# A change to a kernel

A Trainium2 kernel in raw Bass. Each change is traced through the code before it is run; then its result is given, and at the end why.

## The inputs

From the reference program:

~~~python
D_MODEL = 1024
BATCH = 1
SEQ = 256
DEPTH = 2
N_HEADS = 16
HEAD_DIM = D_MODEL // N_HEADS
D_FF = 4 * D_MODEL
N_A_LAYERS = DEPTH // 2
N_B_LAYERS = DEPTH - N_A_LAYERS
MOBA_BLOCK = 256
MOBA_TOPK = 3
MOBA_Q_CHUNK = 16
FOX_Q_BLOCK = 128
RMS_EPS = 1e-6
NEG_INF = -1e30
DEPTH_2 = 1
EXPAND = 2
D_MIX = EXPAND * D_MODEL
D_SSD = D_MIX // 2
D_MLA = D_MIX - D_SSD
SSD_HEAD_DIM = 64
SSD_HEADS = D_SSD // SSD_HEAD_DIM
SSD_GROUPS = 2
SSD_HPG = SSD_HEADS // SSD_GROUPS
SSD_STATE = 128
CONV_WIDTH = 4
CHUNK = 128
MLA_HEADS = 8
QK_NOPE = 64
QK_ROPE = 32
QK_DIM = QK_NOPE + QK_ROPE
V_HEAD = D_MLA // MLA_HEADS
Q_LORA = 384
KV_LORA = 256
ROPE_THETA = 10000.0
Q_BLOCK = 128
D_FF_2 = 2816
N_MOD = 9
EPS = 1e-6
D_CONV = D_SSD + 2 * SSD_GROUPS * SSD_STATE
IN_WIDTHS = (D_SSD, D_SSD, SSD_GROUPS * SSD_STATE, SSD_GROUPS * SSD_STATE,
             SSD_HEADS, Q_LORA, KV_LORA, QK_ROPE)
D_IN_PROJ = sum(IN_WIDTHS)
IN_SPLITS = tuple(int(v) for v in np.cumsum(IN_WIDTHS)[:-1])
def setup_inputs(seed=0):
    out = dict(first_inputs(seed))
    for name, value in second_inputs(seed + 1).items():
        if name != "x":
            out[name + "_2"] = value
    return out
def setup_inputs(seed=0):
    import zlib
    import numpy as np
    out = dict(_drawn_inputs(seed))
    spreads = {}
    factors = {'attn_norm': 8.0,
     'kv_norm': 8.0,
     'mlp_norm': 3.275,
     'final_norm': 2.708,
     'conv_b_2': 7.442,
     'd_skip_2': 7.442,
     'ssd_norm_w_2': 3.302,
     'q_norm_w_2': 8.0,
     'kv_norm_w_2': 3.142,
     'mla_norm_w_2': 3.257,
     'norm_ffn2_2': 3.438}
    for name, (base, spread) in spreads.items():
        noise = np.random.default_rng([zlib.crc32(name.encode()), seed]).standard_normal(out[name].shape)
        drawn = base * np.exp(spread * noise) if base else spread * noise
        out[name] = __import__('jax').numpy.asarray(drawn.astype(out[name].dtype))
    for name, factor in factors.items():
        out[name] = (out[name] * factor).astype(out[name].dtype)
    return out
~~~

## The kernel

This version passes the check below. Parts that the changes do not touch are left out, as marked.

~~~python
import itertools
from contextlib import ExitStack
import numpy as np
import concourse.bass as bass
from concourse import mybir
ALU = mybir.AluOpType
ACT = mybir.ActivationFunctionType
AX_X = mybir.AxisListType.X
F32 = mybir.dt.float32
F32R = mybir.dt.float32r
I32 = mybir.dt.int32
U32 = mybir.dt.uint32
P = 128
S = 256
# ... lines 15 to 21 left out
HM = 8
QK = 96
NOPE = 64
ROPE = 32
VH = 128
QL = 384
KVL = 256
# ... lines 29 to 33 left out
TAILW = 16 + QL + KVL + ROPE
DT0, CQ0, CKV0, KR0 = 0, 16, 16 + QL, 16 + QL + KVL
UNIT = 2048
AW = UNIT // CT
RING = 3
# ... lines 39 to 50 left out
N_FFN = 3 * F2 // AW
U_TAIL = U_FFN1 + N_FFN
U_X = [U_TAIL + k for k in (4, 5, 6, 9, 11, 13)]
U_UQ = U_TAIL + 7
U_KV = [U_TAIL + 10, U_TAIL + 12]
U_Z = U_TAIL + 14
# ... lines 57 to 61 left out
CHUNK0 = {"mlp0": 0, "mlp1": CH1, "ffn1": 2 * CH1, "ffn2": 2 * CH1 + CH2}
MLP_BODY = 3
FFN_BODY = 2
X_BANK = [4, 5, 6, 4, 5, 4]
STAGES = ["attn0", "o0", "mlp0", "kv", "q", "o1", "mlp1", "ffn1", "mix", "lat", "mla", "ssd", "ffn2"]
PAIRS = {s: 3 if s == "lat" else 4 for s in STAGES}
PAIR0 = {s: sum(PAIRS[r] for r in STAGES[:i]) for i, s in enumerate(STAGES)}
TR_STAGES = [s for s in STAGES if s not in ("q", "o0", "o1")]
TR0 = {s: sum(PAIRS[r] for r in TR_STAGES[:i]) for i, s in enumerate(TR_STAGES)}
TR0["q"] = TR0["kv"]
# ... lines 72 to 78 stand in the diff
PART = {"ffn1": 0, "mix": 1, "ffn2": 2, "out": 3}
ROWS_A = [("attn_norm", 16), ("mlp_norm", 16), ("kv_norm", 8), ("norm_ffn1_2", 8), ("norm_mix_2", 8),
          ("norm_ffn2_2", 8), ("ssd_norm_w_2", 8), ("mla_norm_w_2", 8), ("q_norm_w_2", 3), ("kv_norm_w_2", 2),
          ("c_2", 8), ("conv_b_2", 12)]
ROWS_B = [("b_ada_2", 72), ("conv_w_2", 48)]
COL_A = {n: sum(k for _, k in ROWS_A[:i]) for i, (n, _) in enumerate(ROWS_A)}
COL_B = {n: sum(k for _, k in ROWS_B[:i]) for i, (n, _) in enumerate(ROWS_B)}
NA = sum(k for _, k in ROWS_A)
NB = sum(k for _, k in ROWS_B)
# ... lines 88 to 91 left out
def build(nc, t_in, out):
    g = t_in
    with ExitStack() as ctx:
# ... lines 95 to 98 left out
        raw = sb("raw", [P, RING, UNIT])
        whi = sb("whi", [P, RING, UNIT], F32R)
# ... lines 101 to 142 left out
        ps = ctx.enter_context(nc.psum_tensor("ps", [P, 8, 512], F32))
# ... lines 144 to 161 left out
        tail = st[:, 4096:4096 + TT * TAILW].rearrange("p (t n) -> p t n", t=TT)
# ... lines 163 to 186 left out
        w_landed = [sem(f"w_landed{r}") for r in range(RING)]
        w_hi = sem("w_hi")
        w_lo = sem("w_lo")
        w_used = sem("w_used")
# ... lines 191 to 220 left out
        in_hi = sem("in_hi")
        tile_hi = sem("tile_hi")
        tile_ready = sem("tile_ready")
        in_ready = sem("in_ready")
# ... lines 225 to 339 left out
        def slot(n):
            return n % RING
        def w_view(buf, s, kn, n):
            return buf[:, s, 0:kn * n].rearrange("p (c n) -> p c n", c=kn)
        def bank(b, n=512):
# ... lines 345 to 377 left out
        def load_rows(eng, tbl, names, row0):
            for name, k in names:
                v = g[name]
                src = {1: lambda: v.rearrange("(r n) -> r n", n=P),
# ... lines 382 to 384 left out
                eng.dma_start(rows[row0[name]:row0[name] + k, tbl, :], src).then_inc(landed_, 16)
        block = ctx.enter_context(nc.Block())
        @block.sync
        def _(sp):
            for t in range(TT):
                sp.dma_start(x[:, t], g["x"][0, t * P:(t + 1) * P, :]).then_inc(x_landed[t], 16)
            def load(n, s, src, land=None):
# ... lines 392 to 394 left out
                sp.dma_start(w_view(raw, s, kn, w), src).then_inc(w_landed[s], 16)
# ... lines 396 to 435 left out
            def attention(n0, wq, wk, k0, wv, v0):
                for m, u in enumerate(QK_POS):
# ... lines 438 to 440 left out
                    if n0 + u == 0:
                        sp.dma_start(w_view(raw, 0, CT, AW)[:, 0:4], w[:, 0:4, col:col + AW]).then_inc(first_landed, 16)
                        sp.dma_start(w_view(raw, 0, CT, AW)[:, 4:8], w[:, 4:8, col:col + AW]).then_inc(w_landed[0], 16)
# ... lines 444 to 471 left out
            d_units(U_OUT, wout, CT, 4, slice(0, D))
            d_units(U_OUT + 4, wout, 0, 4, slice(0, D))
# ... lines 474 to 481 left out
        def _(pool):
# ... lines 483 to 504 left out
            one = slice(DH, DH + 1)
# ... lines 506 to 536 left out
        def _(act):
            A = nc.scalar
            done = [0]
            def split(n, s, size=UNIT):
                act.wait_ge(w_landed[s], landed(n, s))
                if not isinstance(n, int) or n >= RING:
                    act.wait_ge(w_used, used(n))
                A.activation(whi[:, s, 0:size], raw[:, s, 0:size], ACT.Copy).then_inc(w_hi, 1)
            def landed(n, s):
                if isinstance(n, int):
                    return 16 * (n // RING + 1)
                b, i = n
                return i * 32 + 16 * (b // RING + 1)
            def used(n):
                if isinstance(n, int):
                    return n - RING + 1
                b, i = n
                return i * 6 + (b - RING + 1)
            def splits(upto):
                while done[0] <= upto:
                    split(done[0], slot(done[0]), unit_size(done[0]))
                    done[0] += 1
            def up_split(n):
                s, half = slot(n), UNIT // 2
                act.wait_ge(w_landed[s], landed(n, s))
                act.wait_ge(w_used, used(n))
                A.activation(whi[:, s, 0:half], raw[:, s, 0:half], ACT.Copy).then_inc(up_hi, 1)
                A.activation(whi[:, s, half:UNIT], raw[:, s, half:UNIT], ACT.Copy).then_inc(w_hi, 1)
                done[0] += 1
# ... lines 566 to 572 left out
            def gained(stage_name, dst, gain, shift=None, npairs=4, bank_of=TBANK, ntiles=CT, first=0):
                for j in range(first, npairs):
                    act.wait_ge(tr_done, TR0[stage_name] + j + 1)
                    if stage_name == "q":
                        act.wait_ge(in_ready, PAIR0["kv"] + j + 1)
                    n = min(2, ntiles - 2 * j)
                    for q in range(n):
                        c = 2 * j + q
                        n0 = P if stage_name == "mix" and j == 0 else 0
# ... lines 582 to 587 stand in the diff
                            ins = A.activation(tmp2[:, j % 2, q * S + n0:(q + 1) * S], src, ACT.Identity, scale=gain(c),
                                               bias=shift(c))
                            if c == 0 and stage_name in TILE:
                                ins.then_inc(tile_hi, 1)
                    ins.then_inc(in_hi, 1)
            def scale_rows(idx):
                act.wait_ge(r_ready, idx + 1)
                A.activation(xn[:, 1], x[:, 1], ACT.Copy, scale=newt[:, 2, 1:2]).then_inc(xn1_done, 1)
            def gate_copy(k, factor):
                act.wait_ge(gate_ps, k + 1)
                A.activation(gB[:], banks(0, D), ACT.Copy, scale=factor).then_inc(gate_done, 1)
            def part_squares(b, t):
                for v in range(2):
                    cols = slice(512 * v, 512 * v + 512)
# ... lines 602 to 614 left out
            def half_gained(gain, shift):
                act.wait_ge(half_tr, 1)
                for c in range(2):
                    ins = A.activation(tmp2[:, 0, c * S:c * S + P], ps[:, TBANK[0], c * S:c * S + P], ACT.Identity,
                                       scale=gain(c), bias=shift(c))
                ins.then_inc(half_hi, 1)
            def part_square(b, t, v):
                cols = slice(512 * v, 512 * v + 512)
# ... lines 623 to 639 stand in the diff
                                 scale=newt[:, 2, t:t + 1]).then_inc(xn_act, 1)
            def plain(h0, j, dst):
                act.wait_ge(pv_done, h0 + 4 * (j + 1))
                A.activation(dst, by_c(bank(4 + j % 2)), ACT.Copy).then_inc(in_hi, 1)
            def head_exp(hg, h, src, scale):
                act.wait_ge(maxed, hg + 1)
                if h >= 2:
                    act.wait_ge(p_tr, hg - 1)
                b = h % 2
                A.activation(pb[:, b, 0:P], src(b)[:, 0:P], ACT.Exp, bias=nmx[:, b, 0:1], scale=scale,
                             accum_out=rs[:, 0, h:h + 1])
                A.activation(pb[:, b, P:SEG], src(b)[:, P:SEG], ACT.Exp, bias=nmx[:, b, 1:2], scale=scale,
                             accum_out=rs[:, 1, h:h + 1]).then_inc(exped, 1)
            def p_copy(hg, h):
# ... lines 654 to 656 left out
                A.activation(pt[:, h % 2], bank(2 + h % 2, SEG), ACT.Copy).then_inc(p_copied, 1)
            def w_copy(hg, h):
# ... lines 659 to 661 left out
                A.activation(pt4[:, h % 4], bank(2 + h % 2, SEG), ACT.Copy).then_inc(p_copied, 1)
# ... lines 663 to 668 left out
            def conv_tap0(u):
                act.wait_ge(w_used, U_X[u] + 1)
# ... lines 671 to 681 left out
            def kv_copy(half):
                act.wait_ge(w_used, U_KV[half] + 1)
                src = banks(0, 768).rearrange("p (h n) -> p h n", h=4)
                A.activation(ktok[:, 0].rearrange("p (h n) -> p h n", h=HM)[:, 4 * half:4 * half + 4, 0:NOPE],
                             src[:, :, 0:NOPE], ACT.Copy)
                A.activation(vm[:, 0].rearrange("p (h n) -> p h n", h=HM)[:, 4 * half:4 * half + 4],
                             src[:, :, NOPE:192], ACT.Copy).then_inc(mq_tok, 1)
# ... lines 689 to 705 left out
            def tok_copy(idx, b0, dst):
                act.wait_ge(w_used, TOK_END[idx])
                act.wait_ge(r_ready, idx + 1)
                A.activation(dst, banks(b0, dst.shape[1]), ACT.Copy, scale=newt[:, 2, 0:1]).then_inc(tok_copied, 1)
            def chunk(cs, used_units, b, silu, buf):
                cs1 = cs + 1
                act.wait_ge(w_used, used_units)
# ... lines 713 to 715 left out
                if silu:
                    A.activation(hr, bank(b), ACT.Silu).then_inc(gated, 1)
                    act.wait_ge(h_sq, cs1)
                    A.activation(hh[:, buf].rearrange("p c n -> p (c n)"), hs, ACT.Copy).then_inc(h_hi, 1)
# ... lines 720 to 723 left out
            def gated_chunk(cs, k, gate_used, buf):
                act.wait_ge(w_used, gate_used)
                A.activation(by_c(g_low), both(6, 1), ACT.Copy).then_inc(g_copied, 1)
                act.wait_ge(g_sum, k)
                A.activation(hr, g_full, ACT.Silu).then_inc(gated, 1)
                act.wait_ge(w_used, gate_used + 1)
                A.activation(by_c(u_low), both(4, 1), ACT.Copy).then_inc(u_copied, 1)
                act.wait_ge(h_sq, cs + 1)
                A.activation(hh[:, buf].rearrange("p c n -> p (c n)"), hs, ACT.Copy).then_inc(h_hi, 1)
            def plain_chunk(cs, k, used_units, buf):
                act.wait_ge(w_used, used_units)
                A.activation(by_c(p_low), both(5, 1), ACT.Copy).then_inc(p_copied_low, 1)
# ... lines 736 to 743 left out
                A.activation(hh[:, buf].rearrange("p c n -> p (c n)"), hs, ACT.Copy).then_inc(h_hi, 1)
            def mlp(n0, c0):
                k0 = 0 if n0 == U_MLP0 else CH1 - 2
                def body(i):
                    for j in range(MLP_BODY):
                        used = up_end(n0, i, j, 2, MLP_BODY)
                        if isinstance(i, int) and j == 0:
                            chunk(c0, used, 4, False, 0)
                        else:
                            plain_chunk(i * MLP_BODY + (c0 + j), i * MLP_BODY + (k0 + j - 1), used, j)
# ... lines 754 to 759 left out
                done[0] = n0 + N_MLP
# ... lines 761 to 798 left out
            A.activation(whi[:, 0, 0:1024], raw[:, 0, 0:1024], ACT.Copy).then_inc(first_hi, 1)
            gained("attn0", ah, col(vA, COL_A, "attn_norm"), first=2)
            act.wait_ge(w_landed[0], 16)
            A.activation(whi[:, 0, 1024:UNIT], raw[:, 0, 1024:UNIT], ACT.Copy).then_inc(w_hi, 1)
# ... lines 803 to 818 left out
            A.activation(wfh[:], wf[:], ACT.Copy).then_inc(wf_hi, 1)
# ... lines 820 to 854 left out
            act.wait_ge(w_used, TOK_END[2])
            A.activation(tail[:, 0], banks(0, TAILW), ACT.Copy).then_inc(tail_act, 1)
# ... lines 857 to 880 left out
            act.wait_ge(w_used, U_UQ + 2)
            A.activation(qtok[:, 0], banks(0, 768), ACT.Copy).then_inc(mq_tok, 1)
# ... lines 883 to 898 left out
            A.activation(xs[:, 0], banks(0, D), ACT.Copy).then_inc(xs_tok, 1)
            conv_silu(5)
            splits(U_Z + 3)
            act.wait_ge(w_used, U_Z + 2)
            A.activation(z[:, :, 0:512], ps[:, 6:8], ACT.Silu).then_inc(z_done, 1)
            act.wait_ge(mqk_T, 2)
            for b in range(4):
                ins = A.activation(qTm[0:QK, 2 * b:2 * b + 2], ps[0:QK, b].rearrange("p (h n) -> p h n", h=2), ACT.Copy)
# ... lines 907 to 909 left out
            for k, (lo, hi) in enumerate(O_PARTS):
                if k:
                    act.wait_ge(mla_sq, k)
                for t in range(TT):
                    act.wait_ge(o_ready, 2 * k + t + 1)
                    ins = A.activation(sq_scratch[:, t, 0:(hi - lo) * VH], xn[:, t, lo * VH:hi * VH], ACT.Square,
# ... lines 916 to 918 left out
            A.activation(rowc[0:H], rowf[0:H], ACT.Copy).then_inc(crow_hi, 1)
            act.wait_ge(r_ready, 3)
            A.activation(xn[:, 1], xn[:, 1], ACT.Copy, scale=newt[:, 2, 1:2]).then_inc(mla_act, 1)
            act.wait_ge(ac_done, 1)
            for h in range(H):
# ... lines 924 to 929 left out
                if 1 <= h <= 4:
                    gained("mla", bh, col(vA, COL_A, "mla_norm_w_2"), first=h - 1, npairs=h, bank_of=MLA_BANK)
# ... lines 932 to 943 left out
            part_norm(PART["ffn2"])
            gained("ffn2", ah, *mod(2), bank_of=FFN_BANK)
            up_split(U_FFN2 + 1)
            gate_copy(2, 0.5)
            swiglu(U_FFN2, CHUNK0["ffn2"])
            root_table()
            for t in range(TT):
                part_squares(PART["out"], t)
                root(PART["out"], t)
                act.wait_ge(r_part, 2 * PART["out"] + t + 1)
                act.wait_ge(pre_out, t + 1)
                A.activation(x[:, t, 0:512], hs if t == 0 else hr, ACT.Copy, scale=newt[:, 2, t:t + 1]).then_inc(out_act, 1)
# ... lines 956 to 958 left out
        def _(dve):
            V = nc.vector
            n = [0]
            done = [0]
# ... lines 963 to 966 left out
            def split(u, s, size=UNIT):
                if isinstance(u, int):
                    dve.wait_ge(w_hi, u + 1)
                else:
                    dve.wait_ge(w_hi, u[1] * 6 + (u[0] + 1))
                V.tensor_tensor(wlo[:, s, 0:size], raw[:, s, 0:size], whi[:, s, 0:size].bitcast(F32),
                                ALU.subtract).then_inc(w_lo, 1)
            def splits(upto):
                while done[0] <= upto:
                    split(done[0], slot(done[0]), unit_size(done[0]))
                    done[0] += 1
            def up_split(u, k):
                s, half = slot(u), UNIT // 2
                dve.wait_ge(up_hi, k)
                V.tensor_tensor(wlo[:, s, 0:half], raw[:, s, 0:half], whi[:, s, 0:half].bitcast(F32),
                                ALU.subtract).then_inc(up_lo, 1)
                dve.wait_ge(w_hi, u + 1)
                V.tensor_tensor(wlo[:, s, half:UNIT], raw[:, s, half:UNIT], whi[:, s, half:UNIT].bitcast(F32),
                                ALU.subtract).then_inc(w_lo, 1)
                done[0] += 1
# ... lines 987 to 1011 left out
                link(V.tensor_copy(rB, ps[:, 3, S:2 * S]))
            def norm(j):
                dve.wait_ge(sq_done, 2 * j + 2)
                r = rstd(2, D, r_ready)
                V.tensor_scalar(xn[:, 0], x[:, 0], r[:, 0:1], None, ALU.mult).then_inc(xn_done, 1)
            def flat(a):
                return a.rearrange("p c n -> p (c n)")
# ... lines 1019 to 1043 stand in the diff
                return V.tensor_tensor(lo[:, c], src, hi[:, c].bitcast(F32), ALU.subtract)
            def half_split(t):
                tt = slice(t * P, t * P + P)
                v = tmp2[:, 0].rearrange("p (c n) -> p c n", c=2)[:, :, tt]
                link(V.tensor_copy(ah[:, 0:2, tt], v))
                return V.tensor_tensor(al[:, 0:2, tt], v, ah[:, 0:2, tt].bitcast(F32), ALU.subtract)
            def plain(stage_name, j, hi, lo):
                dve.wait_ge(in_hi, PAIR0[stage_name] + j + 1)
                V.tensor_tensor(lo, by_c(bank(4 + j % 2)), hi.bitcast(F32), ALU.subtract).then_inc(in_ready, 1)
            def qk_copy(n0, m):
                dve.wait_ge(w_used, n0 + QK_POS[m] + 1)
# ... lines 1055 to 1059 left out
            def tok_copy(idx, b0, dst):
                dve.wait_ge(w_used, TOK_END[idx])
                V.tensor_scalar(dst, banks(b0 + 2, dst.shape[1]), newt[:, 2, 1:2], None, ALU.mult).then_inc(tok_copied2, 1)
            def head_max(hg, h, src, scale):
                b = h % 2
                V.tensor_tensor_reduce(src[:, 0:P], src[:, 0:P], maskv[:, P:S], 1.0, LOWEST, ALU.add, ALU.max, mx[:, b, 0:1])
                link(V.tensor_tensor_reduce(src[:, P:SEG], src[:, P:SEG], maskv[:], 1.0, LOWEST, ALU.add, ALU.max,
# ... lines 1067 to 1070 left out
            def o_part(h0, lo, hi):
                dve.wait_ge(exped, h0 + hi)
                link(V.reciprocal(rinv[:, :, lo:hi], rs[:, :, lo:hi]))
                dve.wait_ge(pv_done, h0 + hi)
                half, n = lo // (HM // 2), (hi - lo) * VH
                src = lambda t: ps[:, 7, t * VH:t * VH + VH] if hi == HM else ps[:, 6 - 2 * half + t, 0:n]
                for t in range(TT):
                    V.tensor_tensor(xn[:, t, lo * VH:hi * VH].rearrange("p (h n) -> p h n", n=VH),
                                    src(t).rearrange("p (h n) -> p h n", n=VH),
                                    rinv[:, t, lo:hi].unsqueeze(2).to_broadcast([P, hi - lo, VH]),
# ... lines 1081 to 1136 left out
            def residual_wait(idx, t):
                if t == 0:
                    dve.wait_ge(half_done, HALF0[idx] + 1)
                else:
                    dve.wait_ge(w_used, RES_END[idx])
            def part_wait(idx, t, v):
                if t == TT - 1 and v == 1:
                    dve.wait_ge(w_used, RES_END[idx])
                else:
                    dve.wait_ge(half_done, HALF0[idx] + 2 * t + v + 1)
            def residual(idx, t, v):
                if t == 0:
                    dve.wait_ge(half_done, HALF0[idx] + v + 1)
                else:
                    dve.wait_ge(w_used, RES_END[idx] - 1 + v)
                xv = x[:, t, v * 512:v * 512 + 512]
                V.tensor_tensor(xv, xv, bank(WO_BANK[t][v]), ALU.add).then_inc(x_ready if v else x_half, 1)
            def residual_entry(idx, stage_name, gain):
                for t, v in ((0, 0), (0, 1), (1, 0)):
                    residual(idx, t, v)
                gained(stage_name, ah, al, gain, npairs=2, bank_of=O_BANK)
                residual(idx, 1, 1)
                gained(stage_name, ah, al, gain, first=2, bank_of=O_BANK)
# ... lines 1160 to 1264 left out
            def chunk(cs, b, silu, buf):
# ... lines 1266 to 1274 left out
                V.tensor_tensor(flat(hl[:, buf]), hs, flat(hh[:, buf]).bitcast(F32), ALU.subtract).then_inc(h_ready, 1)
            def gated_chunk(cs, k, buf):
# ... lines 1277 to 1286 left out
                V.tensor_tensor(flat(hl[:, buf]), hs, flat(hh[:, buf]).bitcast(F32), ALU.subtract).then_inc(h_ready, 1)
            def mlp(n0, c0, b0, nb):
                k0 = 0 if n0 == U_MLP0 else CH1 - 2
                def first_body():
                    chunk(c0, 4, False, 0)
                    s, half = slot(n0 + 2), UNIT // 2
                    dve.wait_ge(w_hi, n0 + 3)
                    V.tensor_tensor(wlo[:, s, 0:half], raw[:, s, 0:half], whi[:, s, 0:half].bitcast(F32),
                                    ALU.subtract).then_inc(down_lo, 1)
                    V.tensor_tensor(wlo[:, s, half:UNIT], raw[:, s, half:UNIT], whi[:, s, half:UNIT].bitcast(F32),
                                    ALU.subtract).then_inc(w_lo, 1)
                    split(n0 + 3, slot(n0 + 3))
                    k = 0
                    for j in range(1, MLP_BODY):
# ... lines 1301 to 1307 left out
                        V.tensor_tensor(flat(hl[:, j]), hs, flat(hh[:, j]).bitcast(F32), ALU.subtract).then_inc(h_ready, 1)
# ... lines 1309 to 1316 left out
                def body(i, with_ada=True):
                    k = 0
                    late = isinstance(i, int) and i == 1
                    for j in range(MLP_BODY):
# ... lines 1321 to 1330 left out
                        V.tensor_tensor(flat(hl[:, j]), hs, flat(hh[:, j]).bitcast(F32), ALU.subtract).then_inc(h_ready, 1)
# ... lines 1332 to 1414 left out
            def rows_lo(k):
                dve.wait_ge(crow_hi, k)
                V.tensor_tensor(rowc[32:32 + H], rowf[0:H], rowc[0:H].bitcast(F32), ALU.subtract).then_inc(crow_done, 1)
# ... lines 1418 to 1427 left out
            V.tensor_tensor(wlo[:, 0, 0:1024], raw[:, 0, 0:1024], whi[:, 0, 0:1024].bitcast(F32),
                            ALU.subtract).then_inc(first_lo, 1)
            gained("attn0", ah, al, gcol("attn_norm"), first=2)
            dve.wait_ge(w_hi, 1)
            V.tensor_tensor(wlo[:, 0, 1024:UNIT], raw[:, 0, 1024:UNIT], whi[:, 0, 1024:UNIT].bitcast(F32),
                            ALU.subtract).then_inc(w_lo, 1)
# ... lines 1434 to 1450 left out
            V.tensor_tensor(wfl[:], wf[:], wfh[:].bitcast(F32), ALU.subtract).then_inc(wf_done, 1)
# ... lines 1452 to 1474 left out
            V.scalar_tensor_tensor(sm[:, 5], sm[:, 0], 0.0, sm[:, 4], ALU.min, ALU.subtract).then_inc(lf_done, 1)
# ... lines 1476 to 1504 left out
            dve.wait_ge(w_used, TOK_END[2])
            V.tensor_copy(tail[:, 1], banks(2, TAILW)).then_inc(tail_dve, 1)
# ... lines 1507 to 1528 left out
            dve.wait_ge(w_used, U_UQ + 2)
# ... lines 1530 to 1548 left out
            def kv_copy(half):
                dve.wait_ge(w_used, U_KV[half] + 1)
                src = banks(2, 768).rearrange("p (h n) -> p h n", h=4)
                V.tensor_copy(kt4[:, 1, 4 * half:4 * half + 4, 0:NOPE], src[:, :, 0:NOPE])
                V.tensor_copy(vm[:, 1].rearrange("p (h n) -> p h n", h=HM)[:, 4 * half:4 * half + 4],
                              src[:, :, NOPE:192]).then_inc(mq_tok2, 1)
# ... lines 1555 to 1622 left out
            dve.wait_ge(w_used, U_Z + 4)
# ... lines 1624 to 1667 left out
            dve.wait_ge(x_part, 4 * PART["out"] + 1)
# ... lines 1669 to 1673 left out
            dve.wait_ge(x_part, 4 * PART["out"] + 3)
# ... lines 1675 to 1678 left out
        def _(pe):
# ... lines 1680 to 1685 left out
            def a_unit(n, s, b, xh, xl, stage_name=None):
# ... lines 1687 to 1689 left out
                for c0 in range(0, CT, step):
                    if stage_name == "attn0" and c0 == 0:
                        pe.wait_ge(first_hi, 1)
                    else:
                        pe.wait_ge(w_hi, n + 1)
                    for c in range(c0, c0 + step):
                        if stage_name and c % 2 == 0:
                            pe.wait_ge(in_ready, PAIR0[stage_name] + c // 2 + 1)
# ... lines 1698 to 1709 left out
                ins.then_inc(w_used, 1)
            def entry_unit(n, s, b, xh, xl, stage_name, tile=None, within=None):
                unit_wait(n)
                wh, wl = w_view(whi, s, CT, AW), w_view(wlo, s, CT, AW)
                for c in range(CT):
                    if c == 0 and tile is not None:
                        pe.wait_ge(tile_ready, tile + 1)
                    elif c % 2 == 0 or (c == 1 and tile is not None):
                        pe.wait_ge(in_ready, PAIR0[stage_name] + c // 2 + 1)
# ... lines 1719 to 1726 left out
                ins.then_inc(w_used, 1)
            def up_unit(n, s, b, k):
                wh, wl = w_view(whi, s, CT, AW), w_view(wlo, s, CT, AW)
                for c in range(CT):
                    if c == 0:
                        pe.wait_ge(up_lo, k)
                    elif c == 4:
# ... lines 1734 to 1740 left out
                ins.then_inc(w_used, 1)
            def half_unit(n, s, b, xh, xl, m, stage_name=None):
                unit_wait(n)
                wh, wl = w_view(whi, s, CT, AW), w_view(wlo, s, CT, AW)
# ... lines 1745 to 1750 left out
                if m == AW // P - 1:
                    ins.then_inc(w_used, 1)
            def last_d_unit(n, s, xh, xl, c0):
                unit_wait(n)
                wh, wl = w_view(whi, s, 2, D), w_view(wlo, s, 2, D)
                for t in range(TT):
                    tt = slice(t * P, (t + 1) * P)
# ... lines 1758 to 1762 left out
                    ins.then_inc(half_done if t == 0 else w_used, 1)
            def last_pair(first, last, ready):
                units = (first, last)
                def part(u, t, v, k, row):
                    n, s, xh, xl, c0 = units[u]
                    a_ = (xh, xh, xl)[row][:, c0 + k, t * P:(t + 1) * P]
                    w_ = w_view((whi, wlo, whi)[row], s, 2, D)[:, k, v * 512:v * 512 + 512]
# ... lines 1770 to 1782 left out
                for v in range(2):
                    for u in range(2):
                        for k, row in rows_:
                            ins = part(u, 1, v, k, row)
                        if v == 1:
                            ins.then_inc(w_used, 1)
                        elif u == 1:
                            ins.then_inc(half_done, 1)
            def d_unit(n, s, b0, kn, width, xh, xl, c0, first, last, stage_name=None, per_t=2, halves=None):
                if halves is None:
                    unit_wait(n)
                wh, wl = w_view(whi, s, kn, width), w_view(wlo, s, kn, width)
                for k in range(kn):
# ... lines 1796 to 1801 left out
                    if stage_name and c % 2 == 0:
                        pe.wait_ge(in_ready, PAIR0[stage_name] + c // 2 + 1)
                    for t in range(TT):
                        tt = slice(t * P, (t + 1) * P)
# ... lines 1806 to 1813 left out
                ins.then_inc(w_used, 1)
# ... lines 1815 to 1818 left out
            def transposes(src, ready, bank_of=TBANK, ntiles=CT, before=None):
                for t in range(TT):
                    if isinstance(ready[t], tuple):
                        pe.wait_ge(*ready[t])
                    for c in range(ntiles):
# ... lines 1824 to 1827 left out
                        o = ps[:, bank_of[c // 2], (c % 2) * S + t * P:(c % 2) * S + (t + 1) * P]
                        ins = T.transpose(o, src[:, t, c * P:(c + 1) * P], ident[:])
                        if t == TT - 1 and (c % 2 == 1 or c == ntiles - 1):
                            ins.then_inc(tr_done, 1)
            def raw_T(j, before=None, bank_of=TBANK):
                transposes(x, [{0: (x_half, TT * (j - 1) + t + 1), 4: (x_ready, 2 * (j - 1) + t + 1)}
                               for t in range(TT)], bank_of, before=before)
            def r_rows(k):
                pe.wait_ge(rdiag_done, k + 1)
                T.matmul(ps[:, 3, S:2 * S], cum[:, P:S], rdiag.rearrange("p t n -> p (t n)"), start=True,
# ... lines 1838 to 1844 stand in the diff
                transposes(xn, [(xn_act, 2 * b + 1), {0: (xn_dve, b + 1), 4: (xn_act, 2 * b + 2)}], FFN_BANK)
            def mla_heads(h0):
                def weights_T(h):
                    pe.wait_ge(exped, h0 + h + 1)
                    if h >= 2:
                        pe.wait_ge(p_copied, h0 + h - 1)
                    for k in range(3):
                        ins = T.transpose(ps[:, 2 + h % 2, k * P:(k + 1) * P], pb[:, h % 2, k * P:(k + 1) * P], ident[:])
                    ins.then_inc(p_tr, 1)
                def values(h):
# ... lines 1855 to 1858 left out
                    elif hc == 0:
                        pe.wait_ge(z_raw, 1)
                    cols = slice(hc * VH, (hc + 1) * VH)
# ... lines 1862 to 1877 left out
            def wo_part(n, t, v, c, first, last):
                wh, wl = w_view(whi, slot(n), 4, 512), w_view(wlo, slot(n), 4, 512)
                tt = slice(t * P, (t + 1) * P)
# ... lines 1881 to 1885 left out
            def block_heads(n0, h0, att, stage_name, qh, ql):
# ... lines 1887 to 1892 left out
                def weights_T(h):
# ... lines 1894 to 1896 left out
                    elif h == 0:
# ... lines 1898 to 1901 left out
                def values(h):
                    pe.wait_ge(p_copied, h0 + h + 2)
                    if h >= 8 and h % 4 == 0:
                        pe.wait_ge(in_ready, PAIR0[stage_name] + h // 4 - 1)
# ... lines 1906 to 1927 left out
                for h in range(H):
# ... lines 1929 to 1932 left out
                    elif h < WOVEN:
# ... lines 1934 to 1936 left out
                    else:
                        if h == WOVEN:
                            weights_T(h)
                            unit_wait(n0 + 12)
                            pe.wait_ge(in_ready, PAIR0[stage_name] + 1)
# ... lines 1942 to 1944 left out
                        for c, t in FIRST_WO[h - WOVEN]:
                            if c % 2 == 0 and t == 0:
                                pe.wait_ge(in_ready, PAIR0[stage_name] + c // 2 + 1)
                            ins = wo_part(n0 + 12, t, 0, c, c == 0, False)
                        if h == H - 1:
                            ins.then_inc(w_used, 1)
# ... lines 1951 to 2000 left out
            def wo_units(n0, stage_name, j):
# ... lines 2002 to 2005 left out
                ins.then_inc(w_used, 1)
                for t in range(TT):
                    for v in range(2):
# ... lines 2009 to 2012 left out
                        for c in range(4, 8):
                            if t == 0 and v == 0 and c % 2 == 0:
                                pe.wait_ge(in_ready, PAIR0[stage_name] + c // 2 + 1)
                            ins = wo_part(n0 + 2 + v, t, v, c, False, c == 7)
                        ins.then_inc(half_done if t == 0 else w_used, 1)
            def wide_unit(n, s, b):
                unit_wait(n)
                wh, wl = w_view(whi, s, CT, AW), w_view(wlo, s, CT, AW)
# ... lines 2021 to 2027 left out
                ins.then_inc(w_used, 1)
# ... lines 2029 to 2066 left out
            def swiglu(n0, c0, stage_name, gates):
# ... lines 2068 to 2097 left out
                entry_unit(n0, slot(n0), 4, ah, al, stage_name, TILE[stage_name])
                up_unit(n0 + 1, slot(n0 + 1), 5, {"ffn1": 1, "ffn2": 2}[stage_name])
# ... lines 2100 to 2105 left out
            for _ in range(10):
# ... lines 2107 to 2111 left out
            for _ in range(10):
# ... lines 2113 to 2121 left out
            pe.wait_ge(vecs, 2)
            for u in range(3):
                d_unit(U_ATT0 + U_V + u, slot(U_ATT0 + U_V + u), 4, 2, D, ah, al, 2 * u, u == 0, False)
            pe.wait_ge(krow_done, H)
            block_heads(U_ATT0, 0, 0, "o0", ah, al)
            wo_units(U_WO0, "o0", 1)
            mlp(U_MLP0, 0, "mlp0", 0, ADA0)
# ... lines 2129 to 2135 stand in the diff
                T.matmul(o, wfh[:, c], al[:, c], start=False, stop=False)
                ins = T.matmul(o, wfl[:, c], ah[:, c], start=False, stop=(c == CT - 1))
            ins.then_inc(f_ps, 1)
            a_unit(U_ATT1, slot(U_ATT1), QK_BANK[0], ah, al)
            r_rows(1)
            a_unit(U_ATT1 + 1, slot(U_ATT1 + 1), QK_BANK[1], bh, bl, "q")
            pe.wait_ge(f_copied, 1)
# ... lines 2143 to 2157 left out
            pe.wait_ge(x_part, 4 * PART["ffn1"] + 3)
            gate_rows(0, (0, 1))
            part_T(PART["ffn1"])
            swiglu(U_FFN1, CHUNK0["ffn1"], "ffn1", 1)
            def tail_half(t):
                tt = slice(t * P, (t + 1) * P)
                wh, wl = w_view(whi, slot(U_TAIL), 2, TAILW), w_view(wlo, slot(U_TAIL), 2, TAILW)
                outs = [(ps[:, 2 * t + v // 512, 0:min(512, TAILW - v)], v, min(v + 512, TAILW))
                        for v in range(0, TAILW, 512)]
# ... lines 2167 to 2181 left out
            mix = PART["mix"]
            pe.wait_ge(xn_act, 2 * mix + 1)
            mix_T(0, range(2)).then_inc(half_tr, 1)
            for _ in range(2):
                mix_T(0, range(2, CT))
            unit_wait(U_TAIL)
# ... lines 2188 to 2190 left out
            pe.wait_ge(in_ready, PAIR0["mix"] + 1)
            tail_half(1).then_inc(w_used, 1)
            for u in range(1, 4):
                d_unit(U_TAIL + u, slot(U_TAIL + u), 0, 2, TAILW, ah, al, 2 * u, False, u == 3, "mix")
# ... lines 2195 to 2203 left out
            def z_part(u, t, o, first, last):
                n, c0 = U_Z + u, 4 * (u % 2)
                wh, wl = w_view(whi, slot(n), 4, 512), w_view(wlo, slot(n), 4, 512)
                tt = slice(t * P, (t + 1) * P)
# ... lines 2208 to 2212 left out
            def heads_T(src):
                for h in range(HM):
                    for t in range(TT):
                        ins = T.transpose(ps[0:QK, h // 2, (h % 2) * S + t * P:(h % 2) * S + (t + 1) * P],
                                          src[:, t, h * QK:(h + 1) * QK], ident[:])
# ... lines 2218 to 2224 left out
            pe.wait_ge(in_ready, PAIR0["lat"] + 3)
# ... lines 2226 to 2256 left out
            z_part(2, 1, bank(5), True, True).then_inc(w_used, 1)
# ... lines 2258 to 2277 left out
            z_part(3, 1, bank(4), True, True).then_inc(w_used, 1)
# ... lines 2279 to 2295 left out
            for h in range(H):
# ... lines 2297 to 2302 left out
                elif hc == 0:
                    pe.wait_ge(in_ready, PAIR0["mla"] + 2)
# ... lines 2305 to 2309 left out
            pe.wait_ge(in_ready, PAIR0["mla"] + 4)
# ... lines 2311 to 2318 left out
            pe.wait_ge(x_part, 4 * PART["ffn2"] + 3)
# ... lines 2320 to 2344 left out
~~~

## The check

Each version is built for the chip and then run in the instruction-level simulator with its race detector on. The run must end, and the outputs must be finite and agree with the reference within bounds. A version can fail by a data race, a semaphore race, a deadlock, NaN or inf, wrong values, a read of memory that it has not written, or a refusal by the build. The simulator fills memory that was never written with NaN and refuses most reads of bytes that still belong to an earlier tile.

## Change 1, to the kernel above

~~~diff
--- before.py
+++ after.py
@@ -72,7 +72,7 @@
 NORMS = ["attn0", "mlp0", "kv", "mlp1", "final", "ffn1", "mix", "ffn2", "out"]
 TBANK = [4, 6, 5, 7]
 FFN_BANK = [2, 6, 5, 7]
-TILE = {"ffn1": 0, "ffn2": 1}
+TILE = {"kv": 0, "ffn1": 1, "ffn2": 2}
 MLA_BANK = [4, 7, 2, 3]
 O_PARTS = [(0, 4), (4, 7), (7, 8)]
 Y_BANK = [[5, 6], [4, 7]]
@@ -582,6 +582,8 @@
                         src = ps[:, bank_of[j], q * S + n0:(q + 1) * S]
                         if shift is None:
                             ins = A.activation(dst[:, c], src, ACT.Copy, scale=gain(c))
+                            if c == 0 and stage_name in TILE:
+                                ins.then_inc(tile_hi, 1)
                         else:
                             if j >= 2 and q == 0:
                                 act.wait_ge(in_ready, PAIR0[stage_name] + j - 1)
@@ -623,17 +625,28 @@
                 act.wait_ge(x_part, 4 * b + 2 * t + v + 1)
                 return A.activation(xn[:, t, cols], x[:, t, cols], ACT.Square, scale=D ** -0.5,
                                     accum_out=sums[:, 2 * t + v:2 * t + v + 1])
+            def tail_split(k):
+                n, s = U_TAIL + 1, slot(U_TAIL + 1)
+                v = slice(k * TAILW, (k + 1) * TAILW)
+                if k == 0:
+                    act.wait_ge(w_landed[s], landed(n, s))
+                    act.wait_ge(w_used, used(n))
+                else:
+                    done[0] += 1
+                return A.activation(whi[:, s, v], raw[:, s, v], ACT.Copy)
             def part_norm(b, ahead=None):
                 root_table()
                 for t in range(TT):
                     if ahead and t == 1:
-                        splits(U_TAIL + 1)
+                        tail_split(0)
                         part_square(b, t, 0)
                         half_gained(*ahead)
                         part_square(b, t, 1).then_inc(sq_part, 1)
                     else:
                         part_squares(b, t)
                     root(b, t)
+                    if ahead and t == 1:
+                        tail_split(1).then_inc(w_hi, 1)
                     act.wait_ge(r_part, 2 * b + t + 1)
                     cols = slice(512 * t, D)
                     A.activation(xn[:, t, cols], (xn if b == 0 else x)[:, t, cols], ACT.Copy,
@@ -1019,25 +1032,26 @@
             def gained(stage_name, hi, lo, gain, shift=None, npairs=4, bank_of=TBANK, ntiles=CT, first=0):
                 for j in range(first, npairs):
                     if stage_name in TILE and j == 0:
+                        tile = (lambda c: first_tile(hi, lo, c)) if shift else (lambda c: low_tile(hi, lo, gain, bank_of, c))
                         dve.wait_ge(tile_hi, TILE[stage_name] + 1)
-                        first_tile(hi, lo, 0).then_inc(tile_ready, 1)
+                        tile(0).then_inc(tile_ready, 1)
                         dve.wait_ge(in_hi, PAIR0[stage_name] + 1)
-                        first_tile(hi, lo, 1).then_inc(in_ready, 1)
+                        tile(1).then_inc(in_ready, 1)
                         continue
                     dve.wait_ge(in_hi, PAIR0[stage_name] + j + 1)
                     if stage_name == "mix" and j == 0:
                         ins = half_split(1)
                     elif shift is None:
                         for q in range(min(2, ntiles - 2 * j)):
-                            c = 2 * j + q
-                            src = ps[:, bank_of[j], q * S:(q + 1) * S]
-                            ins = V.scalar_tensor_tensor(lo[:, c], src, gain(c), hi[:, c].bitcast(F32),
-                                                         ALU.mult, ALU.subtract)
+                            ins = low_tile(hi, lo, gain, bank_of, 2 * j + q)
                     else:
                         link(V.tensor_copy(hi[:, 2 * j:2 * j + 2], by_c(tmp2[:, j % 2])))
                         ins = V.tensor_tensor(lo[:, 2 * j:2 * j + 2], by_c(tmp2[:, j % 2]),
                                               hi[:, 2 * j:2 * j + 2].bitcast(F32), ALU.subtract)
                     ins.then_inc(in_ready, 1)
+            def low_tile(hi, lo, gain, bank_of, c):
+                src = ps[:, bank_of[c // 2], (c % 2) * S:(c % 2 + 1) * S]
+                return V.scalar_tensor_tensor(lo[:, c], src, gain(c), hi[:, c].bitcast(F32), ALU.mult, ALU.subtract)
             def first_tile(hi, lo, c):
                 src = tmp2[:, 0, c * S:(c + 1) * S]
                 link(V.tensor_copy(hi[:, c], src))
@@ -1838,7 +1852,7 @@
                          stop=True).then_inc(rrow_ps, 1)
             def part_T(b):
                 pe.wait_ge(xn_act, 2 * b + 1)
-                for _ in range(3):
+                for _ in range(3 if b == PART["ffn1"] else 2):
                     for c in range(CT):
                         T.transpose(ps[:, FFN_BANK[c // 2], (c % 2) * S:(c % 2) * S + P], xn[:, 0, c * P:(c + 1) * P],
                                     ident[:])
@@ -2129,7 +2143,9 @@
             raw_T(2)
             pe.wait_ge(wf_done, 1)
             for c in range(CT):
-                if c % 2 == 0:
+                if c == 0:
+                    pe.wait_ge(tile_ready, TILE["kv"] + 1)
+                elif c == 1 or c % 2 == 0:
                     pe.wait_ge(in_ready, PAIR0["kv"] + c // 2 + 1)
                 o = ps[0:H, 3, 0:S]
                 T.matmul(o, wfh[:, c], ah[:, c], start=(c == 0), stop=False)
~~~

### Trace

1. Hunks in order.
 - `TILE`: "kv" takes 0, "ffn1" 1, "ffn2" 2. This moves the counts of `tile_hi` and `tile_ready`.
 - ACT `gained`: the branch without shift raises `tile_hi` after c = 0. It touches `ah` tile 0 and a bank of `ps`.
 - ACT `part_norm`: `splits(U_TAIL + 1)` becomes `tail_split(0)` and, after `root`, `tail_split(1)`. It touches `whi`, `raw`, `w_hi` and `done`.
 - DVE `gained`: the "kv" stage takes the per-tile path. New `low_tile` reads `ps` and writes `al`.
 - PE `part_T`: three repeats become two outside ffn1.
 - PE forget-gate loop: c = 0 waits `tile_ready`; c = 1 and even c wait `in_ready`.

2. Do the renumbered counts agree? The "kv" stage runs before ffn1, and ffn1 before ffn2. ACT raises `tile_hi` at c = 0 to 1, 2, 3 in that order. DVE waits `TILE[stage_name] + 1`, which is 1, 2, 3. `tile_ready` rises likewise. `entry_unit(n0, ..., TILE[stage_name])` waits `tile + 1`, so 2 and 3 for the two FFNs. The literal counts `{"ffn1": 1, "ffn2": 2}` belong to `up_lo`, which "kv" does not raise. The counts close.

3. Is an increment doubled on one ACT instruction? For "kv" j = 0, n = min(2, 8) = 2. At q = 0 the instruction gets `tile_hi`; at q = 1 `ins` is rebound and gets `in_hi`. Later pairs have c = 2 to 7 and raise only `in_hi`. `in_hi` still rises once per pair. The "q" stage is not in `TILE` and is unaffected. The calls for "kv" are left out, so any `first` argument there is not visible.

4. PE consumer. At c = 0, `tile_ready >= 1` follows DVE's `low_tile(0)`, which follows ACT's write of `ah[:, 0]` through `tile_hi`. Both `ah[:, 0]` and `al[:, 0]` are therefore written. At c = 1 the wait is `in_ready >= PAIR0["kv"] + 1`, raised after `tile(1)`. At c = 2 it is +2, at c = 6 +4, and c = 7 repeats +4. The output is bank 3, columns 0 to 255, with `start` at c = 0 only. The data dependences close. The following `a_unit(U_ATT1, ...)` has no stage but follows c = 7 on PE, after every pair was awaited.

5. `low_tile` arithmetic. For c = 2j + q, `bank_of[c // 2]` is `bank_of[j]` and the columns `(c % 2) * S` match `q * S`. The value is unchanged for the general path. Python closures resolve `low_tile` at call time. `shift` is a function for the FFNs and None for "kv", so the lambda picks the right form. The operation has one PSUM tensor input and one SBUF tensor input, writing SBUF, which is legal for VectorE.

6. When does that PSUM read now happen? ACT issues, for "kv" j = 0:
 - c = 0: reads `ps[:, 4, 0:256]`, writes `ah[:, 0]`, raises `tile_hi` to 1;
 - c = 1: reads `ps[:, 4, 256:512]`, writes `ah[:, 1]`, raises `in_hi`.

 Between them there is no ACT wait: with shift None, the only waits are before the q loop. DVE issues:
 - `dve.wait_ge(tile_hi, 1)`;
 - `low_tile(hi, lo, gain, bank_of, 0)`: reads `ps[:, 4, 0:256]`;
 - `dve.wait_ge(in_hi, PAIR0["kv"] + 1)`;
 - `low_tile(..., 1)`: reads `ps[:, 4, 256:512]`.

7. Is DVE's first read ordered with ACT's c = 1 read? `tile_hi` is complete at the end of c = 0, which is when DVE's may start. DVE waits for `in_hi` only after `low_tile(0)`. ACT does not wait for `tile_ready` anywhere in this branch. So ACT reads bank 4 on 128 partitions while DVE reads bank 4 on the same 128 partitions, in different columns. Whatever the `bank_of` table, `bank_of[0]` holds both c = 0 and c = 1, so the left-out call cannot separate them.

8. Do two reads of disjoint columns matter? The Trainium skill's PSUM page says that two different engines in one bank and 32-partition quadrant at once raise `PSUM_COLLISION`. It states that ScalarE-read with VectorE-read is included, also for disjoint columns, and that readers then mostly get wrong data. The printed code respects this elsewhere. In the "q" stage ACT reads the same banks as DVE's "kv" reads and is held by `act.wait_ge(in_ready, PAIR0["kv"] + j + 1)`; no SBUF data dependence in that loop calls for this wait. The question does not close.

9. Did the old code have this overlap? Previously DVE read bank 4 only after `in_hi >= PAIR0["kv"] + 1`, when ACT had finished both c = 0 and c = 1. ACT then moved on to j = 1, bank 6. For the FFN tiles, DVE's `first_tile` reads `tmp2` in SBUF, while ACT alone reads PSUM. The early tile signal was therefore free of a bank conflict there, and is not for "kv".

10. Can PE add another conflict in that window? PE has finished pair 0 (`tr_done`) and goes on with banks 6, 5, 7, then the gate matmuls into bank 3. Bank 4 is not among them. No further conflict appears here.

11. `tail_split`. `TAILW` = 16 + 384 + 256 + 32 = 688; the halves are columns 0 to 687 and 688 to 1375. Together they cover the two chunks that `w_view(..., 2, TAILW)` reads. The first half waits for landing and slot use; the second follows it on ACT and carries the only `w_hi` increment. ACT is a strict FIFO, so DVE's wait covers the second half; the first completed earlier in the same queue. `done[0]` rises once, which matches if it equals U_TAIL + 1 beforehand. The line that leaves it so is left out.

12. Does delaying `w_hi` past `root(b, 1)` make a cycle? It would if DVE split U_TAIL + 1 before giving what `root` waits on. The DVE mix-norm lines and the body of `root` are left out, so this stays undecided.

13. `part_T` repeats the same transposes into the same locations from `xn[:, 0]`. Two identical passes leave the same values as three. The remaining t = 1 transposes are unchanged. This closes.

14. Weighing. The TILE numbering, the PE waits, `low_tile`'s values and the repeat count hold. The delayed tail split rests on unseen lines. The fault on printed lines is the unordered pair: ACT's c = 1 copy out of `ps[:, bank_of[0], 256:512]` against DVE's `low_tile(0)` on the same bank. It comes in the "kv" stage, before any tail work. The forecast is a PSUM bank conflict reported as a data race.

Verdict before the run: it fails with a data race (chance of passing: 14 in 100).

### Result

The version failed with a data race.

~~~text
PsumBankConflict: PSUM bank conflict (core 0): DVE READ(ps) and the earlier Activation READ(ps) both use PSUM bank 4, partitions 0-31, and nothing orders them: the earlier instruction is Activation instruction #200 and engine DVE is only synchronized with Activation instructions through #199.
Prior Instruction I-1095 : ACT Activation out=[dt.float32r@a2_set+512:[[4096, 128], [1, 256]]] in=[dt.float32@ps_set+2304:[[4096, 128], [1, 256]], 0, dt.float32@vA_set+33:[[105, 128], [1, 1]], 0] func=ActivationFunctionType.Copy  update:S[in_hi]++1
Current Instruction I-2761 : DVE TensorScalarPtr wait:S[tile_hi]>=1 out=[dt.float32r@a2_set+256:[[4096, 128], [1, 256]]] in=[dt.float32@ps_set+2048:[[4096, 128], [1, 256]], dt.float32@vA_set+32:[[105, 128], [1, 1]], dt.float32@a2_set:[[4096, 128], [1, 256]]] op0=AluOpType.mult reverse0=False op1=AluOpType.subtract reverse1=False apply_transpose=False is_tensor_scalar_addr=False is_scalar_tensor_tensor=True is_tensor_tensor_scan=False negate_second_output=False  update:S[tile_ready]++1
~~~

## Trying a fix

Steps 6 to 8 found this: Activation #200 is the c = 1 copy and I-2761 is `low_tile` for tile 0, both reading bank 4, with DVE synchronized only through #199. ACT's c = 1 copy must wait for `tile_ready`, keeping tile 0's early release.

~~~diff
--- before.py
+++ after.py
@@ -582,4 +582,6 @@
                         src = ps[:, bank_of[j], q * S + n0:(q + 1) * S]
                         if shift is None:
+                            if c == 1 and stage_name in TILE:
+                                act.wait_ge(tile_ready, TILE[stage_name] + 1)
                             ins = A.activation(dst[:, c], src, ACT.Copy, scale=gain(c))
                             if c == 0 and stage_name in TILE:
~~~

The bank 4 reads become a chain: ACT c = 0, DVE tile 0, ACT c = 1, DVE tile 1. DVE needs only `tile_hi` for tile 0, so no cycle arises inside the stage. A deadlock remains possible if left-out DVE lines before "kv" need later ACT work. The delayed `w_hi` of `tail_split` is the other risk, a second fault that the first may have hidden. The tail lines kept their data coverage, so passing is likely. Chance of passing: 80 in 100.

The patched version passed the check.

The run confirms that the added wait closes the bank 4 pair and, in the simulator, that neither feared deadlock occurs; the patched version was not run on a chip. The patch cures the fault with no more order than it needs. It keeps tile 0's early release and gives up only the overlap of ACT's second copy with DVE's first tile. The forecast's deadlock risk was a guess at left-out lines.

## Why change 1 failed

The deciding rule is in the message and in the Trainium skill's PSUM page: accesses by two engines to one bank and quadrant must be ordered, reads and disjoint columns included. Before the change, DVE's wait on `in_hi` covered both of ACT's reads.

A chip is exposed too: the page reports `PSUM_COLLISION` and mostly wrong data for overlapping ScalarE and VectorE reads. This kernel on a chip is not run.

The trace in hindsight. The forecast was right. Steps 6 to 8 decided it: same bank, no wait between ACT's two tiles, and reads counted as a conflict.

Step 4 is false at "c = 7 repeats +4": the condition is `c == 1 or c % 2 == 0`, so c = 7 executes no wait; the +4 wait at c = 6 covers it.

Steps 11 and 12 rested on left-out lines for `done[0]` and for a cycle through `root`. The patched version keeps `tail_split` and the two-repeat `part_T`, so its pass settles in the simulator the doubts of 11 and 12, and agrees with 13. It also keeps "kv" in `TILE`, `low_tile` and the PE waits, which agrees with steps 2, 4 and 5 on the counts and values.

To carry over. When a signal is moved from the end of a pair of tiles to its first tile, check whether the released engine accesses a PSUM bank and 32-partition quadrant that the signalling engine still accesses for the second tile; on trn2 accesses by two different engines to one bank and quadrant need an order, even when both are reads of disjoint columns.
